# A change to a kernel

A Trainium2 kernel in Tile. Each change is traced through the code before it is run; then its result is given, and at the end why.

## The inputs

From the reference program:

~~~python
D_MODEL = 1024
BATCH = 1
SEQ = 512
DEPTH = 2
N_EVEN = (DEPTH + 1) // 2
N_ODD = DEPTH // 2
MLA_HEADS = 8
MLA_Q_RANK = 384
MLA_KV_RANK = 256
MLA_NOPE = 64
MLA_ROPE = 32
MLA_V = 64
MLA_QK = MLA_NOPE + MLA_ROPE
Q_BLOCK = 128
RET_HEADS = 8
RET_DK = 64
RET_DV = 64
RET_CHUNK = 128
RET_DECAY_BASE = 5.0
GLA_HEADS = 4
GLA_DK = 128
GLA_DV = 256
GLA_GATE_RANK = 16
GLA_TAU = 16.0
GLA_CHUNK = 64
D_FF = 2816
CONV_W = 3
ROPE_THETA = 10000.0
EPS = 1e-6
EVEN_SPLIT = (MLA_Q_RANK, MLA_KV_RANK, MLA_ROPE,
              RET_HEADS * RET_DK, RET_HEADS * RET_DK, RET_HEADS * RET_DV, RET_HEADS * RET_DV)
EVEN_IN = MLA_Q_RANK + MLA_KV_RANK + MLA_ROPE + 2 * RET_HEADS * RET_DK + 2 * RET_HEADS * RET_DV
EVEN_OUT = MLA_HEADS * MLA_V + RET_HEADS * RET_DV
ODD_SPLIT = (GLA_HEADS * GLA_DK, GLA_HEADS * GLA_DK, GLA_HEADS * GLA_DV, GLA_HEADS * GLA_DV,
             GLA_GATE_RANK, GLA_GATE_RANK)
ODD_OUT = GLA_HEADS * GLA_DV
D_MIX = D_MODEL
FOX_HEADS = 8
N_GROUPS = 4
def setup_inputs(seed=0):
    out = dict(first_inputs(seed))
    for name, value in second_inputs(seed + 1).items():
        if name != "x":
            out[name + "_2"] = value
    return out
def setup_inputs(seed=0):
    import zlib
    import numpy as np
    out = dict(_drawn_inputs(seed))
    spreads = {}
    factors = {'mla_q_norm': 8.0,
     'mla_kv_norm': 8.0,
     'mla_q_head_norm': 8.0,
     'mla_k_head_norm': 8.0,
     'ret_out_norm': 13.175,
     'gla_b_gate_fwd': 2.996,
     'gla_b_gate_bwd': 3.142,
     'gla_out_norm': 12.255,
     'ffn_conv_b': 2.75,
     's5_a_re_2': 64.0,
     's5_a_im_2': 31.928,
     's5_log_dt_2': 36.304,
     's5_b_re_2': 45.888,
     's5_b_im_2': 49.872,
     's5_c_re_2': 48.296,
     's5_c_im_2': 51.496,
     's5_b_glu_2': 200.0,
     'mlstm_conv_b_2': 48.455,
     'mlstm_i_bias_2': 64.0,
     'moe_b_group_2': 27.109,
     'moe_b_expert_2': 27.149,
     'ffn_norm': 4.205}
    for name, (base, spread) in spreads.items():
        noise = np.random.default_rng([zlib.crc32(name.encode()), seed]).standard_normal(out[name].shape)
        drawn = base * np.exp(spread * noise) if base else spread * noise
        out[name] = jnp.asarray(drawn.astype(out[name].dtype))
    for name, factor in factors.items():
        out[name] = (out[name] * factor).astype(out[name].dtype)
    return out
~~~

## The kernel

This version passes the check below. Parts that the changes do not touch are left out, as marked.

~~~python
# ... lines 1 to 5 stand in the diff
from concourse import mybir
F32 = mybir.dt.float32
F32R = mybir.dt.float32r
BF16 = mybir.dt.bfloat16
I32 = mybir.dt.int32
ACT = mybir.ActivationFunctionType
ALU = mybir.AluOpType
AX = mybir.AxisListType
PSUM = bass.MemoryType.PSUM
P = 128
S = 512
# ... lines 17 to 20 left out
class Ctx:
    def __init__(self, tc, ctx):
        self.tc, self.nc = tc, tc.nc
        nc = tc.nc
        E = ctx.enter_context
        self.gconst = self.const = E(tc.tile_pool(name="gconst", bufs=1))
        self.res = E(tc.tile_pool(name="res", bufs=8))
        self.rings = [(E(tc.tile_pool(name="wp", bufs=2)), 2, 2)]
# ... lines 29 to 31 left out
        self.ident = self.const.tile([P, P], F32, name="ident")
# ... lines 33 to 37 left out
        self.ps = E(tc.tile_pool(name="ps", bufs=1, space=PSUM))
# ... lines 39 to 41 left out
    def pool(self, stack, name, bufs, **kw):
        return stack.enter_context(self.tc.tile_pool(name=name, bufs=bufs, reuse_waits="tile", **kw))
# ... lines 44 to 59 left out
        self.const, self.small = (self.pool(self.phases, name + n, i, side="right") for n, i in (("c", 1), ("s", 2)))
# ... lines 61 to 66 left out
    def u(self, name, shape=None, dt=F32):
        return self.up.tile([P, 512], dt, tag="u", name=name, bufs=self.nu)
    def x(self, name):
        return self.res.tile([P, 512], F32, tag="x", name=name, bufs=8)
    def h(self, name):
        return self.res.tile([P, 512], F32, tag="h", name=name, bufs=4)
# ... lines 73 to 75 left out
        return self.ps.tile([P, 512], F32, tag=tag, name=tag, bufs=2)
    def mm(self):
        return self.bank("mm")
    def tr(self):
        return self.bank("tr")
    def sm(self):
        return self.bank("sm")
    def sc(self):
        return self.bank("sc")
    def load(self, src, bufs=1, eng=None):
        if isinstance(src, Packed):
            return src.ap
        self.nl += 1
        t = self.const.tile(list(src.shape), src.dtype, name=f"c{self.nl}")
        (eng or self.nc.scalar).dma_start(t, src)
        return t
# ... lines 92 to 97 left out
    def wraw(self, name):
        pool, br, _ = self.rings[-1]
        return pool.tile([P, 2048], F32, tag="wraw", name=name, bufs=br)
    def weight(self, src, n, eng=None, parts=3):
        nc = self.nc
        pool, br, bh = self.rings[self.nw % len(self.rings)]
        raw = pool.tile([P, 2048], F32, tag="wraw", name="wraw", bufs=br)
        nc.sync.dma_start(raw[:, :n], src)
        hi = pool.tile([P, 2048], F32R, tag="whi", name="whi", bufs=bh)
# ... lines 107 to 138 left out
        for _ in range(3):
# ... lines 140 to 143 left out
    def copy(self, out, in_):
        self.nc2 += 1
        if self.nc2 % 2 or not self.turns:
            self.nc.scalar.activation(out=out, in_=in_, func=ACT.Copy)
        else:
            self.nc.vector.tensor_copy(out=out, in_=in_)
# ... lines 150 to 172 left out
        ps = self.sm()
# ... lines 174 to 177 left out
        V, ps = self.nc.vector, self.colsum(acc)
        r, v, a = (self.small.tile([P, 4], F32, tag="rms" + i, name="rms" + i) for i in "rva")
        self.nc.scalar.activation(out=r, in_=ps, func=ACT.Sqrt, scale=1.0 / n, bias=self.eps(eps))
        V.tensor_scalar(out=v, in0=ps, scalar1=-0.5 / n, scalar2=-0.5 * eps, op0=ALU.mult, op1=ALU.add)
        V.reciprocal(out=r, in_=r)
        V.tensor_tensor(out=a, in0=r, in1=r, op=ALU.mult)
        V.tensor_tensor(out=a, in0=a, in1=v, op=ALU.mult)
        V.scalar_tensor_tensor(out=r, in0=a, scalar=1.5, in1=r, op0=ALU.add, op1=ALU.mult)
# ... lines 186 to 192 left out
        ps = self.tr()
        nc.tensor.matmul(ps, self.ones, d, start=True, stop=True)
# ... lines 195 to 206 left out
def weave(*parts):
    live = [[g, n, 0] for g, n in parts]
    while live:
        p = min(live, key=lambda p: p[2] / p[1])
        p[2] += 1
        try:
            next(p[0])
        except StopIteration:
            live.remove(p)
def chain(*gens):
    for g in gens:
        yield from g
def split_g(K, xT, g):
    xh, xl = [], []
    for k in range(8):
        h, l = K.ur("xh"), K.ur("xl")
        K.split_into(h, l, xT[k], g[:, k:k + 1])
        xh.append(h)
        xl.append(l)
    return xh, xl
def norm_cols(K, xT):
    acc = K.u("acc")
    for k in range(8):
        K.sumsq_add(acc, xT[k], k == 0)
    return K.rms_cols(acc, 1024, 1e-6)
def norm_split(K, xT, g):
    acc = K.u("acc")
    for k in range(7):
        K.sumsq_add(acc, xT[k], k == 0)
# ... lines 236 to 252 stand in the diff
            pg, pv = K.mm(), K.sc()
            for c, ps in ((0, pg), (1, pv)):
                for k in range(8):
                    K.mm3(ps, wh[:, k, c, :], wl[:, k, c, :], xh[k], xl[k], k == 0, k == 7)
            gt = K.u("gt")
            nc.vector.tensor_tensor(out=gt, in0=pg, in1=rb, op=ALU.mult)
            y = K.u("y")
            nc.scalar.activation(out=y, in_=gt, func=ACT.Identity, scale=cw[:, f, 1:2], bias=cb[:, f:f + 1])
            nc.vector.scalar_tensor_tensor(out=y[:, 1:512], in0=gt[:, 0:511], scalar=cw[:, f, 0:1], in1=y[:, 1:512],
                                           op0=ALU.mult, op1=ALU.add)
            nc.vector.scalar_tensor_tensor(out=y[:, 0:511], in0=gt[:, 1:512], scalar=cw[:, f, 2:3], in1=y[:, 0:511],
                                           op0=ALU.mult, op1=ALU.add)
            nc.scalar.activation(out=y, in_=y, func=ACT.Silu)
            v = K.u("v")
            nc.vector.tensor_tensor(out=v, in0=pv, in1=rb, op=ALU.mult)
            nc.vector.tensor_tensor(out=v, in0=v, in1=y, op=ALU.mult)
            h, l = (K.small.tile([P, 512], F32R, tag="hh", name=n, bufs=NH) if j < NH // 2 else K.ur(n) for n in ("hh", "hl"))
            K.split_into(h, l, v)
            hh.append(h)
            hl.append(l)
        for d in range(8):
            wh, wl = K.weight(w_down[half, d], 1408)
            wh = wh[:, :1408].rearrange("p (k n) -> p k n", k=11)
            wl = wl[:, :1408].rearrange("p (k n) -> p k n", k=11)
            ps = (K.mm, K.sc)[d % 2]()
# ... lines 278 to 283 stand in the diff
    return np.ascontiguousarray(w.reshape(2, 11, P, 8, P).transpose(0, 3, 2, 1, 4)).reshape(2, 8, P, 1408)
def lay_col(v):
    return np.ascontiguousarray(v.reshape(-1, P).T)
TWO_PI_1 = 6.28125
TWO_PI_2 = float(np.float32(2.0 * np.pi - 6.28125))
INV_2PI = float(np.float32(1.0 / (2.0 * np.pi)))
PI_IN = 3.1415925
def sincos(K, sin, cos, ang, tmp):
# ... lines 292 to 300 left out
    nc.scalar.activation(out=cos, in_=ab, func=ACT.Sin, scale=-1.0, bias=K.eps(float(np.float32(np.pi / 2)))[0:ab.shape[0]])
def rope_tables(K, pos, inv):
    nc = K.nc
    c = K.const
    p = K.load(pos)
# ... lines 306 to 320 left out
        ps = K.mm()
# ... lines 322 to 331 left out
        ps = K.mm()[:, :n]
# ... lines 333 to 337 left out
    ps = K.mm()[:n]
# ... lines 339 to 341 left out
def bc(ap, n):
    return ap.unsqueeze(2).to_broadcast([ap.shape[0], ap.shape[1], n])
def layer0(K, xT, A, late):
# ... lines 345 to 347 left out
    small = K.small
    AD, MU, SU = ALU.add, ALU.mult, ALU.subtract
    V, G = nc.vector, nc.gpsimd
# ... lines 351 to 353 left out
    V.tensor_scalar(out=go, in0=K.load(A["ret_norm"]), scalar1=0.5, scalar2=None, op0=MU)
# ... lines 355 to 362 left out
    V.tensor_copy(out=rc, in_=rc0)
# ... lines 364 to 367 left out
    def low_rank():
        for j in range(5):
            ps, = proj_T(K, A["w_c"][j] if j else w_c0, 1, 8, xh, xl)
            h, l = K.ur("ch"), K.ur("cl")
            gg = gq[:, j:j + 1] if j < 3 else gkv[:, j - 3:j - 2]
# ... lines 373 to 377 left out
        V.tensor_copy(out=krT, in_=proj_few(K, A["w_kr"], 32, xh, xl))
    low = low_rank()
    for _ in range(2):
# ... lines 381 to 419 left out
    V.tensor_scalar(out=rtab[1], in0=rtab[0], scalar1=0.125, scalar2=None, op0=MU)
    rqT, rkT, rv = ([K.u("rT") for _ in range(4)] for _ in range(3))
    for _ in chain(ret_rows(0, rqT), ret_rows(1, rkT), ret_values()):
# ... lines 423 to 427 left out
    V.tensor_scalar(out=sr, in0=y, scalar1=1.0 / 9, scalar2=1.0 / 8, op0=MU, op1=AD)
    for i in range(7, 0, -1):
        V.tensor_tensor(out=sr, in0=sr, in1=y, op=MU)
        V.tensor_scalar(out=sr, in0=sr, scalar1=1.0 / i, scalar2=None, op0=AD)
    V.tensor_tensor(out=sr, in0=sr, in1=y, op=MU)
    V.tensor_scalar(out=sr, in0=sr, scalar1=-1.0, scalar2=None, op0=MU)
    V.tensor_scalar(out=un, in0=y, scalar1=-1.0, scalar2=1.0, op0=MU, op1=AD)
    V.tensor_scalar(out=un, in0=un, scalar1=1e-19, scalar2=None, op0=ALU.max)
    nc.scalar.activation(out=lg, in_=un, func=ACT.Ln)
    V.tensor_scalar(out=msk, in0=y, scalar1=0.0625, scalar2=None, op0=ALU.is_lt)
    V.copy_predicated(lg, msk, sr)
    it = small.tile([P, 896], I32, tag="D", name="it")
    G.iota(it, pattern=[[1, 896]], base=-384, channel_multiplier=-1)
    dp, dm = c.tile([P, 896], F32, name="dp"), c.tile([P, 896], F32, name="dm")
    G.tensor_scalar(out=dp, in0=it, scalar1=0.0, scalar2=None, op0=ALU.max)
    G.tensor_scalar(out=dm, in0=it, scalar1=-1.0, scalar2=0.0, op0=MU, op1=ALU.max)
# ... lines 444 to 450 left out
    def retention():
        for pair in range(4):
            Ds = []
            for h in (2 * pair, 2 * pair + 1):
                D = small.tile([P, 896], F32, tag="D", name="D")
# ... lines 456 to 489 left out
        ps = K.colsum(acc)
        v, r2 = small.tile([P, 4], F32, tag="sv", name="sv"), small.tile([P, 4], F32, tag="sr2", name="sr2")
        o = c.tile([P, 4], F32, name="s" + nm)
        V.tensor_tensor(out=r2, in0=rc, in1=rc, op=MU)
        V.tensor_tensor(out=v, in0=ps, in1=r2, op=MU)
        V.tensor_scalar(out=v, in0=v, scalar1=1.0 / n, scalar2=1e-6, op0=MU, op1=AD)
        r = K.rsqrt(v, 4, nm)
        V.tensor_tensor(out=o, in0=r, in1=rc, op=MU)
# ... lines 498 to 501 left out
    V.tensor_tensor(out=gqk, in0=ghq[:, 0:64], in1=ghk[:, 0:64], op=MU)
    qC, qS, kC, kS = (c.tile([P, 4, 2, 16], F32, name=n) for n in ("qC", "qS", "kC", "kS"))
    for C, Sn, gh in ((qC, qS, ghq), (kC, kS, ghk)):
# ... lines 505 to 508 left out
    pr = K.sm()
# ... lines 510 to 513 left out
    V.tensor_tensor(out=k3, in0=pr[:, :128].rearrange("p (t n) -> p t n", n=32), in1=bc(rc, 32), op=MU)
    ssr = c.tile([P, 4], F32, name="ssr")
    tk = small.tile([P, 4, 32], F32, tag="tk", name="tk", bufs=1)
    V.tensor_tensor(out=tk, in0=k3, in1=k3, op=MU)
    V.tensor_reduce(out=ssr, in_=tk, axis=AX.X, op=AD)
    kr = c.tile([P, 4, 2, 16], F32, name="kr")
    ta, tb = small.tile([P, 4, 2, 16], F32, tag="ta", name="ta", bufs=1), small.tile([P, 4, 2, 16], F32, tag="tb", name="tb", bufs=1)
    V.tensor_tensor(out=ta, in0=krr, in1=kC, op=MU)
    V.tensor_tensor(out=tb, in0=krr, in1=kS, op=MU)
    V.tensor_tensor(out=kr[:, :, 0], in0=ta[:, :, 0], in1=tb[:, :, 1], op=SU)
    V.tensor_tensor(out=kr[:, :, 1], in0=ta[:, :, 1], in1=tb[:, :, 0], op=AD)
    sk2, s22 = c.tile([P, 4], F32, name="sk2"), c.tile([P, 4], F32, name="s22")
    V.tensor_tensor(out=sk2, in0=sk, in1=sk, op=MU)
    V.tensor_tensor(out=s22, in0=sq, in1=sq, op=MU)
# ... lines 528 to 541 left out
        for t, ps in proj_N(K, A["w_ukv"][b], 512, ckh, ckl):
# ... lines 543 to 550 left out
        V.tensor_tensor(out=sn, in0=sn, in1=bc(sk2, 4), op=MU)
        V.tensor_tensor(out=sn, in0=sn, in1=bc(ssr, 4), op=AD)
        nf = sn.rearrange("p t h -> p (t h)")
        V.tensor_scalar(out=nf, in0=nf, scalar1=1.0 / 96, scalar2=1e-6, op0=MU, op1=AD)
        r = K.rsqrt(nf, 16, "rk").rearrange("p (t h) -> p t h", h=4)
        V.tensor_tensor(out=r2, in0=r, in1=bc(sk, 4), op=MU)
# ... lines 557 to 563 left out
        for t, ps in proj_N(K, A["w_uq"][b], 384, cqh, cql):
# ... lines 565 to 579 left out
        V.tensor_tensor(out=scq, in0=ssq, in1=bc(s22, 4), op=MU)
        sf = scq.rearrange("p t h -> p (t h)")
        V.tensor_scalar(out=sf, in0=sf, scalar1=1.0 / 96, scalar2=1e-6, op0=MU, op1=AD)
        r = K.rsqrt(sf, 16, "scq")
        V.scalar_tensor_tensor(out=scq, in0=r.rearrange("p (t h) -> p t h", h=4), scalar=96.0 ** -0.5, in1=bc(sq, 4), op0=MU, op1=MU)
        scf[b], scn[b] = sf, c.tile([P, 16], F32, name=f"scn{b}")
        V.tensor_scalar(out=scn[b], in0=sf, scalar1=-1.0, scalar2=None, op0=MU)
    def scores(pair, t, i, den):
        h, b = 2 * pair + i, pair // 2
        ps = K.sc()
        nc.tensor.matmul(ps, qT[h][:96, t * P:(t + 1) * P], kT[h][:96, :], start=True, stop=True)
        mx = small.tile([P, 1], F32, tag="mx", name="mx", bufs=4)
        V.tensor_reduce(out=mx, in_=ps, axis=AX.X, op=ALU.max)
        i = t * 4 + h % 4
        V.tensor_scalar(out=mx, in0=mx, scalar1=scn[b][:, i:i + 1], scalar2=None, op0=MU)
# ... lines 595 to 599 left out
    for _ in attention(K, scores, lambda t: 4, vN, ah, al):
        pass
    for _ in out(0):
        pass
def attention(K, scores, blocks, vN, ah, al, result=None):
# ... lines 605 to 613 left out
        K.nc.vector.reciprocal(out=r, in_=r)
        K.nc.vector.tensor_scalar(out=pm[u][:, :n], in0=pm[u][:, :n], scalar1=r, scalar2=None, op0=ALU.mult)
# ... lines 616 to 622 left out
    def values(u):
        pair, t, _ = units[u]
        if u % 8 == 0:
            po[pair] = K.sm()
        n = blocks(t)
        for k in range(n):
            for i in range(2):
                h = 2 * pair + i
                nc.tensor.matmul(po[pair][i * 64:i * 64 + 64, t * P:(t + 1) * P], vN[k][:, h * 64:h * 64 + 64],
                                 PT[u + i][:, k * P:(k + 1) * P], start=k == 0, stop=k == n - 1)
        if u % 8 == 6:
            ah[pair], al[pair] = result(), result()
            K.split_into(ah[pair], al[pair], po[pair])
# ... lines 636 to 647 left out
        for d, ps in enumerate(proj_T(K, w[b], 4, 4, ah, al)):
# ... lines 649 to 674 left out
def layer1(K, xT, A):
    nc = K.nc
    K.phase("l1")
    c, small, V, G = K.const, K.small, nc.vector, nc.gpsimd
    AD, MU, SU = ALU.add, ALU.mult, ALU.subtract
    g = K.load(A["mix_g1"])
    go = c.tile([P, 8], F32, name="go")
    V.tensor_scalar(out=go, in0=K.load(A["gla_norm"]), scalar1=0.5, scalar2=None, op0=MU)
# ... lines 683 to 702 left out
    V.tensor_copy(out=rc, in_=rc0)
# ... lines 704 to 706 left out
    def queries_keys(h):
        qk[h] = []
        for i, ps in enumerate(proj_T(K, A["w_gqk"][h], 2, 8, xh, xl)):
            t = (K.h if i == 0 else K.u)("gqk")
            V.scalar_tensor_tensor(out=t, in0=ps, scalar=128.0 ** -0.5 if i == 0 else 1.0, in1=rb, op0=MU, op1=MU)
            qk[h].append(t)
            yield
    v = {}
    def values(h):
        v[h] = [None] * 4
        for t, ps in proj_N(K, A["w_gv"][h], 256, xh, xl):
            if t % 2 == 0:
                o = K.u("gv")
            v[h][t] = o[:, t % 2 * 256:t % 2 * 256 + 256]
            nc.scalar.activation(out=v[h][t], in_=ps, func=ACT.Copy, scale=rc[:, t:t + 1])
            yield
# ... lines 723 to 760 left out
    def decays(h, d):
# ... lines 762 to 795 left out
        for n, p in enumerate([0, 1, 2] if d == 0 else [3, 2, 1]):
            st = K.sm()
# ... lines 798 to 806 left out
    def outputs(h):
# ... lines 808 to 823 left out
        for p in range(4):
            if p % 2 == 0:
                pos.append(K.sc())
            o, cs = pos[p // 2][:, half(p)], slice(p * P, p * P + P)
# ... lines 828 to 833 left out
        s2, rv = K.u("s2"), small.tile([P, 4], F32, tag="gv", name="gv")
# ... lines 835 to 895 left out
def to_N(K, xT, h):
    for b in range(2):
        for t in range(4):
            pt = K.tr()
            for j in range(4):
                K.nc.tensor.transpose(pt[:, j * P:(j + 1) * P], xT[b * 4 + j][:, t * P:(t + 1) * P], K.ident)
            h[t][b] = (K.h, K.x)[b]("hN")
            K.copy(h[t][b], pt)
            yield
# ... lines 905 to 934 left out
def cmul(eng, o_re, o_im, a, b, t1, t2, conj=False):
    eng.tensor_tensor(out=t1, in0=a[0], in1=b[0], op=ALU.mult)
    eng.tensor_tensor(out=t2, in0=a[1], in1=b[1], op=ALU.mult)
    eng.tensor_tensor(out=o_re, in0=t1, in1=t2, op=ALU.add if conj else ALU.subtract)
    eng.tensor_tensor(out=t1, in0=a[0], in1=b[1], op=ALU.mult)
    eng.tensor_tensor(out=t2, in0=a[1], in1=b[0], op=ALU.mult)
    eng.tensor_tensor(out=o_im, in0=t1, in1=t2, op=ALU.subtract if conj else ALU.add)
def cmul_stack(eng, outs, a, b, t1, t2, conj=False):
    ops = (ALU.add, ALU.subtract) if conj else (ALU.subtract, ALU.add)
    for i in range(2):
        eng.tensor_tensor(out=t1, in0=a[0], in1=b[i], op=ALU.mult)
        eng.tensor_tensor(out=t2, in0=a[1], in1=b[1 - i], op=ALU.mult)
        for par in range(2):
            r = slice(par * 64, par * 64 + 64)
# ... lines 949 to 960 stand in the diff
    V.tensor_tensor(out=th, in0=aim, in1=dt, op=MU)
    mag, em1 = exp_acc(K, x, "mag")
# ... lines 963 to 968 stand in the diff
    V.tensor_tensor(out=PW[:, 0, 1], in0=mag, in1=cs, op=MU)
    V.tensor_tensor(out=PW[:, 1, 1], in0=mag, in1=sn, op=MU)
# ... lines 971 to 976 stand in the diff
    V.scalar_tensor_tensor(out=nr, in0=nr, scalar=-2.0, in1=t1, op0=MU, op1=AD)
    V.tensor_tensor(out=den, in0=are, in1=are, op=MU)
    V.tensor_tensor(out=t1, in0=aim, in1=aim, op=MU)
    V.tensor_tensor(out=den, in0=den, in1=t1, op=AD)
    V.reciprocal(out=den, in_=den)
# ... lines 982 to 1020 stand in the diff
        V.tensor_copy(out=bbS[par][0:64], in_=bbr[r])
        V.tensor_copy(out=bbS[par][64:128], in_=bbi[r])
# ... lines 1023 to 1047 stand in the diff
        for j in range(8):
            g = b * 8 + j
            for r in range(2):
                rr = slice(r * 64, r * 64 + 64)
                nc.tensor.matmul(ps[rr, j * 64:(j + 1) * 64], uc[g // 16][:, g % 16, :], K.ident[:, r::2], start=True, stop=True)
        o = K.u("U")
        K.copy(o, ps)
        U.append(o)
        yield
    Ug = lambda g: U[g // 8][:, (g % 8) * 64:(g % 8) * 64 + 64]
    Hs = []
    f = lambda x: x.rearrange("p a b -> p (a b)")
    for half in range(2):
        prs = slice(half * 8, half * 8 + 8)
        pv = []
        for i in range(2):
            ps = K.sc()
            for j in range(8):
                pair = half * 8 + j
                for par in range(2):
                    w = Wt[pair // 4][i]
                    nc.tensor.matmul(ps[par * 64:par * 64 + 64, j * 64:(j + 1) * 64],
                                     w[:, (pair % 4) * P + par * 64:(pair % 4) * P + par * 64 + 64], Ug(2 * pair + par),
                                     start=True, stop=True)
            pv.append(ps)
            yield
        er, ei = f(Er[:, prs]), f(Ei[:, prs])
        vr, vi, t1, t2 = K.u("vr"), K.u("vi"), K.u("vt1"), K.u("vt2")
        cmul(V, vr, vi, (er, ei), (pv[0], pv[1]), t1, t2, conj=True)
        r0 = f(R0[half])
# ... lines 1078 to 1082 left out
        for h in hs:
            V.memset(h3(h)[:, :, 0:1], 0.0)
        s = slice(0, 63)
        cmul_stack(V, [h3(h)[:, :, 1:64] for h in hs], (h3(er)[:, :, s], h3(ei)[:, :, s]), (h3(gr)[:, :, s], h3(gi)[:, :, s]),
# ... lines 1087 to 1142 stand in the diff
        for q in range(2):
            ps = K.mm()
            for g4 in range(4):
                for half in range(2):
                    g = b * 16 + half * 8 + q * 4 + g4
                    pair, par = g // 2, g % 2
                    o = ps[half * 64:half * 64 + 64, g4 * P:(g4 + 1) * P]
                    nc.tensor.matmul(o, Ug(g), T[g // 8][:, g % 8, :], start=True, stop=False)
                    nc.tensor.matmul(o, Hs[pair // 8][par][:, (pair % 8) * 64:(pair % 8) * 64 + 64],
                                     CP[pair // 4][par][:, (pair % 4) * P:(pair % 4) * P + P], start=False, stop=True)
            for tt in range(2):
                K.copy(Ys[tt].rearrange("p (t g c) -> p t g c", t=4, g=8)[:, :, q * 4:q * 4 + 4, :],
                       ps.rearrange("p (g t c) -> p t g c", g=4, t=8)[:, tt * 4:tt * 4 + 4])
            yield
        for tt in range(2):
            pt = K.tr()
            for i in range(4):
                nc.tensor.transpose(pt[:, i * P:(i + 1) * P], Ys[tt][:, i * P:(i + 1) * P], K.ident)
            for half in range(2):
                nc.scalar.activation(out=yT[2 * b + half].rearrange("p (n t) -> p t n", t=8)[:, tt * 4:tt * 4 + 4],
# ... lines 1163 to 1202 left out
def ln_stats(K, z):
    nc, small = K.nc, K.small
    V = nc.vector
    st = small.tile([P, 2, 6], F32, tag="lnst", name="lnst")
# ... lines 1207 to 1209 left out
    V.bn_aggr(out=mv, in_=st)
# ... lines 1211 to 1226 left out
        nc.vector.tensor_tensor(out=z[i], in0=z[i], in1=g[i], op=ALU.mult)
        (last or nc.gpsimd).tensor_tensor(out=z[i], in0=z[i], in1=b[i], op=ALU.add)
def load_rows(K, src, tiles=None):
    o = tiles or [K.u("lnr") for _ in range(2)]
# ... lines 1231 to 1237 stand in the diff
    AD, MU = ALU.add, ALU.mult
    idb = c.tile([P, P], BF16, name="idb")
    V.tensor_copy(out=idb, in_=K.ident)
    cm = c.tile([P, P], BF16, name="cm")
    V.memset(cm, 0.0)
    G.affine_select(out=cm, in_=cm, pattern=[[-1, P]], compare_op=ALU.is_ge, fill=NEG, base=0, channel_multiplier=1)
    idr = c.tile([8, 8], F32R, name="idr")
    V.tensor_copy(out=idr, in_=K.ident[:8, :8])
    xh, xl = [], []
    for k in range(8):
        h_, l_ = K.ur("xh"), K.ur("xl")
        K.split_into(h_, l_, xT[k])
        xh.append(h_)
        xl.append(l_)
    uc = [k4(K, "uc").rearrange("p (g n) -> p g n", g=16) for _ in range(2)]
    qT, kT, vN = [], [], []
    cTh, cTl = (c.tile([8, 512], F32R, name=n) for n in ("cTh", "cTl"))
    def inputs():
        xa = [[x_.rearrange("p (m a) -> p a m", a=4) for x_ in xs] for xs in (xh, xl)]
        for b in range(2):
            wh, wl = (w.rearrange("p (k n) -> p k n", k=8) for w in K.weight(A["w_u"][b], 2048))
            for a in range(4):
                ps = K.mm()[:, :256]
                for k in range(8):
                    K.mm3(ps, xa[0][k][:, a], xa[1][k][:, a], wh[:, k, :], wl[:, k, :], k == 0, k == 7)
                K.copy(uc[b][:, :, a * 16:(a + 1) * 16], ps.rearrange("p (g c) -> p g c", c=16))
                yield
    def queries_keys():
        for o, w in ((qT, "w_fq"), (kT, "w_fk")):
            for b in range(2):
                for ps in proj_T(K, A[w][b], 2, 8, xh, xl):
                    t = K.u("fqk")
                    K.copy(t, ps)
                    o.append(t)
                    yield
    def forget():
        ls, z = log_forget(K, proj_few(K, A["w_f"], 8, xh, xl)[:8], K.load(A["fox_fb"])[:8], 8)
        V.tensor_tensor_scan(out=z, data0=z, data1=ls, initial=0.0, op0=AD, op1=AD)
        V.tensor_scalar(out=z, in0=z, scalar1=-8.0, scalar2=None, op0=MU)
        K.split_into(cTh, cTl, z)
        yield
    def values():
        for b in range(2):
            for t, ps in proj_N(K, A["w_fv"][b], 256, xh, xl):
                if b == 0:
                    vN.append(K.x("fv"))
                K.copy(vN[t][:, b * 256:(b + 1) * 256], ps)
                yield
    ah, al = [None] * 8, [None] * 8
    yT = []
# ... lines 1288 to 1307 left out
    def glu():
        bgl = c.tile([P, 4], F32, name="bgl")
        V.tensor_scalar(out=bgl, in0=K.load(A["b_glu"]), scalar1=0.5, scalar2=None, op0=MU)
        yh, yl = [], []
        for k in range(4):
            h_, l_ = K.ur("yh"), K.ur("yl")
            K.split_into(h_, l_, yT[k])
            yh.append(h_)
            yl.append(l_)
        for b in range(2):
            for i, ps in enumerate(proj_T(K, A["w_glu"][b], 2, 4, yh, yl)):
# ... lines 1319 to 1321 left out
                V.scalar_tensor_tensor(out=z, in0=z, scalar=1.0, in1=yT[j], op0=AD, op1=MU)
                ah[4 + j], al[4 + j] = K.ur("ah"), K.ur("al")
                K.split_into(ah[4 + j], al[4 + j], z, 0.5)
# ... lines 1325 to 1332 stand in the diff
        if not spare:
            t = k4(K, "ah", F32R)
            spare.extend((t[:, 512:], t[:, :512]))
        return spare.pop()
    weave((attention(K, scores, lambda t: t + 1, vN, ah, al, result), 37),
          (chain(outputs, glu(), out_proj(K, hN, w_out[1], ah, al, 4)), 30))
    ws = [K.weight(w, 2048) for w in w_out[0]]
    g, b = ([t[:, :512], t[:, 512:]] for t in (k4(K, "g"), k4(K, "b")))
    expert_pools(K, "m0", 7)
    for x, src in ((g, gb[0]), (b, gb[1])):
        load_rows(K, src, x)
    parts, choose, R = route()
    out_proj_ln(K, hN, ws, ah, al, 0, g, b, *parts)
    choose()
    return R
def prep2(z):
    w = z["even_w_in_2"][0]
    ph = lambda a: np.ascontiguousarray(a.reshape(16, 2, 64, -1).transpose(1, 2, 0, 3)).reshape(P, -1)
    rep = np.ascontiguousarray(np.broadcast_to(z["s5_log_dt_2"][0][:, None], (32, 64)))
    return dict(
# ... lines 1353 to 1356 left out
        s5_br=ph(z["s5_b_re_2"][0]), s5_bi=ph(z["s5_b_im_2"][0]),
        s5_cr=ph(z["s5_c_re_2"][0].transpose(0, 2, 1)), s5_ci=ph(z["s5_c_im_2"][0].transpose(0, 2, 1)),
        s5_d=np.ascontiguousarray(z["s5_d_2"][0].T), w_glu=lay_T(z["s5_w_glu_2"][0], 2), b_glu=lay_col(z["s5_b_glu_2"][0]))
NE = 16
BIG = 1.0e30
OOB = 8192.0
CAP = 128
NR = 4
def expert_pools(K, name, units):
    K.span(name, units, keep=True)
    K.ring(name, 2, 3)
def router(K, hN, A, D, tag):
    nc, c, small = K.nc, K.const, K.small
    V, G = nc.vector, nc.gpsimd
# ... lines 1371 to 1382 left out
    wr, br, ws = c.tile([P, 8, 20], F32, name=tag + "wg"), c.tile([P, 20], F32, name=tag + "bg"), c.tile([P, 20], F32, name=tag + "ws")
# ... lines 1384 to 1392 left out
    def tile(t):
        hT = []
        for i in range(2):
            pt = K.tr()
            for j in range(4):
                nc.tensor.transpose(pt[:, j * P:(j + 1) * P], hN[t][i][:, j * P:(j + 1) * P], K.ident)
            hT.append(K.u("hT"))
            K.copy(hT[i], pt)
        o = state[t] = K.sm()[:, :20]
        for k in range(8):
            nc.tensor.matmul(o, hT[k // 4][:, k % 4 * P:k % 4 * P + P], wr[:, k], start=k == 0, stop=k == 7)
# ... lines 1404 to 1412 left out
    R = dict(rank=keep("rank", [P, 8]), rhs=keep("rhs", [P, 8, 2, 16], BF16), idx=keep("idx", [P, 16], I32), row=keep("row", [P, 8], I32), eb=keep("eb", [P, 8]),
# ... lines 1414 to 1417 left out
    def first_max(x, mx, oh, m):
        wide = lambda a: a.to_broadcast(list(x.shape))
# ... lines 1420 to 1424 left out
    def choose():
# ... lines 1426 to 1434 left out
        E = c.tile([P, 2, 4, 16], F32, name=tag + "E")
# ... lines 1436 to 1498 left out
def experts(K, hN, A, D, R, rows, tag):
    nc, tc, small = K.nc, K.tc, K.small
    V, G = nc.vector, nc.gpsimd
    idx = R["idx"]
    def load(e, i):
        eng = G if (i == 2 or e < 2) and e < NE - 1 else V
        return K.weight(A[tag + ("_w_gate", "_w_up", "_w_down")[i]][e], 2048, eng, 4 if e < 4 else 1 if e < NE - 1 else 2)
    gb = [load_rows(K, r, [K.x("lnr") for _ in range(2)]) for r in rows]
# ... lines 1507 to 1557 left out
    for e in range(NE + 1):
        if e < NE:
            W = [load(e, i) for i in range(3)]
# ... lines 1561 to 1648 left out
def prep_moe(z, l):
    wr = np.concatenate([z["moe_w_group_2"][l], z["moe_w_expert_2"][l].transpose(1, 0, 2).reshape(1024, 16)], 1)
    return dict(
        wr=lay_N(wr, 1)[0], br=rows(np.concatenate([z["moe_b_group_2"][l], z["moe_b_expert_2"][l].reshape(-1)])),
        w_gate=np.stack([lay_N(w, 1)[0] for w in z["moe_w_gate_2"][l]]), w_up=np.stack([lay_N(w, 1)[0] for w in z["moe_w_up_2"][l]]),
        w_down=np.stack([lay_N(w, 1)[0] for w in z["moe_w_down_2"][l]]))
def prep_const():
    ar = lambda n: np.arange(n, dtype=np.float32)
    return dict(iota=rows(ar(P)), pcol=ar(P).reshape(P, 1), tokb=rows(np.tile(ar(4) * P - OOB, 2)), eb=rows(ar(NE) * P))
def layer3(K, hN, A, w_out, gb, tokens, expert_pools, route):
    nc = K.nc
    V, G = nc.vector, nc.gpsimd
# ... lines 1661 to 1667 left out
    def values(c):
        ws = [[w.rearrange("p (k n) -> p k n", k=8) for w in K.weight(A["w_mv"][2 * c + i], 2048)] for i in range(2)]
        for t in range(4):
            s = slice(t * P, (t + 1) * P)
            for i, (wh, wl) in enumerate(ws):
                ps = (K.mm, K.sc)[i]()[:, :256]
                for k in range(8):
                    K.mm3(ps, xh[k][:, s], xl[k][:, s], wh[:, k, :], wl[:, k, :], k == 0, k == 7)
                h = 4 * c + 2 * i
                nc.scalar.activation(out=v[:, t, h:h + 2, 0:128], in_=ps.rearrange("p (h d) -> p h d", d=P), func=ACT.Copy)
            yield
# ... lines 1679 to 1697 left out
    def gates():
        ps, ib = proj_few(K, A["w_if"], 40, xh, xl), K.load(A["if_b"])
        ls, z = log_forget(K, ps[32:40], ib[32:40], 8)
        m, st = K.u("mM")[:8], K.u("mst")[:40]
# ... lines 1702 to 1714 left out
    def queries_keys(h):
        for j, ps in enumerate(proj_T(K, A["w_mqk"][h], 2, 8, xh, xl)):
            i = 8 * j + h
            y = K.u("mqk")
            nc.scalar.activation(out=y, in_=ps, func=ACT.Identity, scale=cw[:, i, 3:4], bias=cb[:, i:i + 1])
            for d in range(1, 4):
                V.scalar_tensor_tensor(out=y[:, d:], in0=ps[:, :512 - d], scalar=cw[:, i, 3 - d:4 - d], in1=y[:, d:], op0=MU, op1=AD)
            K.silu2(y)
            qk.append(y)
            yield
# ... lines 1725 to 1731 left out
    def head(h):
# ... lines 1733 to 1741 left out
        W = [K.u("W") for _ in range(3)]
        Ws = [W[0], W[1][:, :384], W[2][:, :256], W[1][:, 384:]]
# ... lines 1744 to 1800 left out
def prep3(z):
# ... lines 1802 to 1805 left out
    return dict(
# ... lines 1807 to 1810 left out
PACKS = (
    (("mix_g", 8), ("q_norm", 3), ("kv_norm", 2), ("inv", 48), ("q_head", 96), ("k_head", 96), ("theta", 16), ("ret_norm", 4)),
    (("f0_g", 8), ("f0_cw", 66), ("f0_cb", 22), ("mix_g1", 8), ("gla_norm", 8), ("b_gate", 8), ("f1_g", 8), ("f1_cw", 66),
     ("f1_cb", 22), ("fox_fb", 1), ("s5_are", 16), ("s5_aim", 16), ("s5_ldt", 16), ("b_glu", 4), ("m0_wr", 160), ("m0_br", 20),
# ... lines 1815 to 1817 left out
def unpack(K, A, i):
    n = A[f"pk{i}"].shape[1]
    t = K.gconst.tile([P, n], F32, name=f"pk{i}")
# ... lines 1821 to 1824 left out
        o += w
def program(tc, A, out):
    nc = tc.nc
# ... lines 1828 to 1834 stand in the diff
        K.span("a", 42)
        layer0(K, xT, A, lambda: unpack(K, A, 1))
        K.start_turns(1, 0)
        ffn(K, xT, A["f0_up"], A["f0_cw"], A["f0_cb"], A["f0_down"], A["f0_g"], "f0")
# ... lines 1839 to 1849 stand in the diff
        Xs, gb = experts(K, hN, A, D, R, lns[3], "m1")
        for t in combine(K, hN, D, R, Xs, gb):
            for i in range(2):
                nc.sync.dma_start(out[t * P:(t + 1) * P, i * 512:(i + 1) * 512], hN[t][i])
        K.close()
def prep(z):
    z = {n: np.asarray(a) for n, a in z.items()}
    a = dict(xT=np.ascontiguousarray(z["x"][0].T.reshape(8, P, 512).transpose(1, 0, 2)))
    a.update(prep0(z))
    a.update(prep1(z))
    a.update(prep2(z))
    a.update(prep3(z))
    a.update(prep_const())
    for l in range(2):
# ... lines 1864 to 1869 left out
        for n, v in prep_moe(z, l).items():
            a[f"m{l}_{n}"] = v
# ... lines 1872 to 1891 left out
~~~

## The check

Each version is built for the chip and then run in the instruction-level simulator with its race detector on. The run must end, and the outputs must be finite and agree with the reference within bounds. A version can fail by a data race, a semaphore race, a deadlock, NaN or inf, wrong values, a read of memory that it has not written, or a refusal by the build. The simulator fills memory that was never written with NaN and refuses most reads of bytes that still belong to an earlier tile. Tile gives a tile its slot at its first write; tiles of one tag take their slots in the order in which the code first writes them, while other ready work may be reordered; a deadlock over slots is found when the kernel is built.

## Change 1, to the kernel above

~~~diff
--- before.py
+++ after.py
@@ -1,5 +1,4 @@
 from contextlib import ExitStack
-from itertools import islice
 import numpy as np
 import concourse.bass as bass
 import concourse.tile as tile
@@ -236,17 +235,19 @@
     xs = split_g(K, xT, g)
     K.sumsq_add(acc, xT[7], False)
     return *xs, K.rms_cols(acc, 1024, 1e-6)
-def ffn(K, xT, w_up, conv_w, conv_b, w_down, norm_g, tag):
+def ffn(K, xT, w_up, conv_w, conv_b, w_down, norm_g, tag, beside=None):
     nc = K.nc
     K.phase(tag)
     g, cb = K.load(norm_g), K.load(conv_b)
     cw = K.load(conv_w).rearrange("p (f c) -> p f c", c=3)
     xh, xl, rc = norm_split(K, xT, g)
     rb = K.row_bcast(rc, "rb")
+    beside = beside() if beside else iter(())
     for half in range(2):
         hh, hl = [], []
         for j in range(11):
             f = half * 11 + j
+            next(beside, None)
             wh, wl = K.weight(w_up[f], 2048, nc.gpsimd if f < 2 else None)
             wh = wh.rearrange("p (k c n) -> p k c n", k=8, c=2)
             wl = wl.rearrange("p (k c n) -> p k c n", k=8, c=2)
@@ -278,6 +279,8 @@
             for k in range(11):
                 K.mm3(ps, wh[:, k, :], wl[:, k, :], hh[k], hl[k], k == 0, k == 10)
             nc.vector.tensor_tensor(out=xT[d], in0=xT[d], in1=ps, op=ALU.add)
+    for _ in beside:
+        pass
 def lay_up(w):
     return np.ascontiguousarray(w.reshape(8, P, 2, 22, P).transpose(3, 1, 0, 2, 4)).reshape(22, P, 2048)
 def lay_down(w):
@@ -949,12 +952,18 @@
             eng.tensor_tensor(out=outs[par][i * 64:i * 64 + 64], in0=t1[r], in1=t2[r], op=ops[i])
 def k4(K, name, dt=F32):
     return K.const.tile([P, 1024], dt, tag="k4", name=name, bufs=6)
-def s5_states(K, A, uc, S):
+def s5_params(K, A, D):
     nc = K.nc
     V, G, c, small = nc.vector, nc.gpsimd, K.const, K.small
     AD, MU, SU = ALU.add, ALU.mult, ALU.subtract
     are, aim, ldt = K.load(A["s5_are"]), K.load(A["s5_aim"]), K.load(A["s5_ldt"])
     t = lambda n, dt=F32: small.tile([P, 16], dt, tag="sv" + n, name=n, bufs=1)
+    work = lambda n: small.tile([P, 512], F32, tag="sw", name=n, bufs=6)
+    two = lambda x: (x[:, :256], x[:, 256:])
+    v3 = lambda a: a.rearrange("p (a b) -> p a b", b=16)
+    (br, bi), (cr, cn) = two(K.h("br")), two(K.h("cr"))
+    for o, n in ((br, "s5_br"), (bi, "s5_bi"), (cr, "s5_cr"), (cn, "s5_ci")):
+        nc.scalar.dma_start(o, A[n])
     dt, _ = exp_acc(K, ldt, "dt")
     x, th, t1, t2 = t("x"), t("th"), t("t1"), t("t2")
     V.tensor_tensor(out=x, in0=are, in1=dt, op=MU)
@@ -963,6 +972,12 @@
     sn, cs, hs = t("sn"), t("cs"), t("hs")
     sincos(K, sn, cs, th, (t("ki", I32), t("kf"), t("ab")))
     nc.scalar.activation(out=hs, in_=th, func=ACT.Sin, scale=0.5)
+    zero = work("zero")
+    G.memset(zero, 0.0)
+    for quad in range(4):
+        for i in range(2):
+            nc.sync.dma_start(D["t"][quad, :, 4 * i:4 * i + 4], zero.rearrange("p (a b) -> p a b", b=P))
+    yield
     PW = c.tile([P, 2, 9, 16], F32, name="PW")
     V.memset(PW[:, 0, 0], 1.0)
     V.memset(PW[:, 1, 0], 0.0)
@@ -971,6 +986,7 @@
     l1 = (PW[:, 0, 1], PW[:, 1, 1])
     for j in range(2, 9):
         cmul(V, PW[:, 0, j], PW[:, 1, j], l1, (PW[:, 0, j - 1], PW[:, 1, j - 1]), t1, t2)
+    yield
     nr, zr, zi, den = t("nr"), t("zr"), t("zi"), t("den")
     V.tensor_tensor(out=nr, in0=hs, in1=hs, op=MU)
     V.tensor_tensor(out=t1, in0=em1, in1=cs, op=MU)
@@ -982,39 +998,37 @@
     cmul(V, zr, zi, (are, aim), (nr, l1[1]), t1, t2, conj=True)
     V.tensor_tensor(out=zr, in0=zr, in1=den, op=MU)
     V.tensor_tensor(out=zi, in0=zi, in1=den, op=MU)
-    m8, ph = t("m8"), c.tile([P, 2, 16], F32, name="ph")
+    m8, ph = K.m8, (t("ph0"), t("ph1"))
     V.tensor_tensor(out=m8, in0=mag, in1=mag, op=MU)
     V.tensor_tensor(out=m8, in0=m8, in1=m8, op=MU)
     V.tensor_tensor(out=m8, in0=m8, in1=m8, op=MU)
     pr, pi = cs, sn
     for i in range(3):
-        nr_, ni_ = (ph[:, 0], ph[:, 1]) if i == 2 else (t(f"pr{i}"), t(f"pi{i}"))
+        nr_, ni_ = ph if i == 2 else (t(f"pr{i}"), t(f"pi{i}"))
         V.tensor_tensor(out=t1, in0=pr, in1=pr, op=MU)
         V.tensor_tensor(out=t2, in0=pi, in1=pi, op=MU)
         V.tensor_tensor(out=nr_, in0=t1, in1=t2, op=SU)
         V.scalar_tensor_tensor(out=ni_, in0=pr, scalar=2.0, in1=pi, op0=MU, op1=MU)
         pr, pi = nr_, ni_
-    Er, Ei = (k4(K, n).rearrange("p (a b) -> p a b", a=16) for n in ("Er", "Ei"))
-    T1, T2 = K.u("e1").rearrange("p (a b) -> p a b", a=16), K.u("e2").rearrange("p (a b) -> p a b", a=16)
-    V.tensor_copy(out=Er[:, :, 0], in_=ph[:, 0])
-    V.tensor_copy(out=Ei[:, :, 0], in_=ph[:, 1])
-    L = 1
-    while L < 64:
-        b = tuple(E[:, :, L - 1:L].to_broadcast([P, 16, L]) for E in (Er, Ei))
-        cmul(V, Er[:, :, L:2 * L], Ei[:, :, L:2 * L], (Er[:, :, 0:L], Ei[:, :, 0:L]), b, T1[:, :, :L], T2[:, :, :L])
-        L *= 2
-    R0 = [K.u("R0").rearrange("p (a b) -> p a b", b=64) for _ in range(2)]
-    for i in range(2):
-        V.tensor_copy(out=R0[i], in_=bc(m8[:, i * 8:i * 8 + 8], 64))
-        V.memset(R0[i][:, :, 0:1], 0.0)
-    br, bi = K.u("br")[:, :256], K.u("bi")[:, :256]
-    nc.scalar.dma_start(br, A["s5_br"])
-    nc.scalar.dma_start(bi, A["s5_bi"])
-    v3 = lambda a: a.rearrange("p (a b) -> p a b", b=16)
-    bb, bs = K.u("bb"), K.u("bs")
+    yield
+    T1, T2 = (x.rearrange("p (a b) -> p a b", a=8) for x in two(work("et")))
+    for hf in range(2):
+        prs = slice(hf * 8, hf * 8 + 8)
+        Er, Ei = (work(n).rearrange("p (a b) -> p a b", a=8) for n in ("Er", "Ei"))
+        V.tensor_copy(out=Er[:, :, 0], in_=ph[0][:, prs])
+        V.tensor_copy(out=Ei[:, :, 0], in_=ph[1][:, prs])
+        L = 1
+        while L < 64:
+            b = tuple(E[:, :, L - 1:L].to_broadcast([P, 8, L]) for E in (Er, Ei))
+            cmul(V, Er[:, :, L:2 * L], Ei[:, :, L:2 * L], (Er[:, :, 0:L], Ei[:, :, 0:L]), b, T1[:, :, :L], T2[:, :, :L])
+            L *= 2
+        for n, E in (("er", Er), ("ei", Ei)):
+            nc.sync.dma_start(D[n][:, prs], E)
+        yield
+    bb, bs = K.h("bb"), K.h("bs")
     bbr, bbi = v3(bb[:, 0:256]), v3(bb[:, 256:512])
     bbS = [v3(bs[:, i * 256:i * 256 + 256]) for i in range(2)]
-    s1, s2 = K.u("s1")[:, :256], K.u("s2")[:, :256]
+    s1, s2 = two(work("s1"))
     cmul(V, bbr, bbi, (bc(zr, 16), bc(zi, 16)), (v3(br), v3(bi)), v3(s1), v3(s2))
     for par in range(2):
         r = slice(par * 64, par * 64 + 64)
@@ -1023,25 +1037,67 @@
     yield
     wide = lambda a: a.to_broadcast([P, 4, 8, 16])
     PWv = PW.rearrange("p i s a -> p i a s")
-    Wt = []
-    Ws = []
+    x4 = lambda w: w.rearrange("p (a s c) -> p a s c", a=4, s=8)
     for quad in range(4):
         prs = slice(quad * 4, quad * 4 + 4)
-        Ws.append([K.u("Wr"), K.u("Wi")])
-        x4 = lambda w: w.rearrange("p (a s c) -> p a s c", a=4, s=8)
+        Ws = [work("Wr"), work("Wi")]
         pw = tuple(wide(PWv[:, i, prs, 7::-1].unsqueeze(3)) for i in range(2))
-        cmul(V, *(x4(w) for w in Ws[quad]), pw, tuple(wide(b[:, prs].unsqueeze(2)) for b in (bbr, bbi)), x4(K.u("a1")), x4(K.u("a2")))
+        cmul((G, V)[quad % 2], *(x4(w) for w in Ws), pw, tuple(wide(b[:, prs].unsqueeze(2)) for b in (bbr, bbi)), x4(work("a1")), x4(work("a2")))
         yield
-    for quad in range(4):
-        out = []
-        for w in Ws[quad]:
+        for i, w in enumerate(Ws):
             pt = K.sm()
             for j in range(4):
                 nc.tensor.transpose(pt[:, j * P:(j + 1) * P], w[:, j * P:(j + 1) * P], K.ident)
-            o = K.u("Wt")
+            o = work("Wt")
             K.copy(o, pt)
-            out.append(o)
-        Wt.append(out)
+            nc.sync.dma_start(D["wt"][quad, :, i], o)
+    V.tensor_scalar(out=cn, in0=cn, scalar1=-1.0, scalar2=None, op0=MU)
+    cs_ = K.h("cs")
+    cS = [v3(cs_[:, i * 256:i * 256 + 256]) for i in range(2)]
+    for par in range(2):
+        r = slice(par * 64, par * 64 + 64)
+        V.tensor_copy(out=cS[par][0:64], in_=v3(cr)[r])
+        V.tensor_copy(out=cS[par][64:128], in_=v3(cn)[r])
+    dcol = K.load(A["s5_d"])
+    dg = small.tile([16, 8, 16], F32, tag="dg", name="dg", bufs=1)
+    for quad in range(4):
+        prs = slice(quad * 4, quad * 4 + 4)
+        CP = [work("CP0"), work("CP1")]
+        pw = tuple(wide(PWv[:, i, prs, 1:9].unsqueeze(3)) for i in range(2))
+        cmul_stack((G, V)[quad % 2], [x4(w) for w in CP], pw, tuple(wide(v3(b)[:, prs].unsqueeze(2)) for b in (cr, cn)), x4(work("a1")), x4(work("a2")),
+                   conj=True)
+        for par in range(2):
+            nc.sync.dma_start(D["cp"][quad, :, par], CP[par])
+        yield
+        Kc = small.tile([16, 8, P], F32, tag="Kc", name="Kc", bufs=1)
+        for par in range(2):
+            ps = K.sm()
+            for pair in range(4):
+                pg = quad * 4 + pair
+                o = ps[0:16, pair * P:(pair + 1) * P]
+                nc.tensor.matmul(o[:, 0:16], bbS[par][:, pg], cS[par][:, pg], start=True, stop=True)
+                nc.tensor.matmul(o[:, 16:128], bbS[par][:, pg], CP[par][:, pair * P:pair * P + 112], start=True, stop=True)
+            K.copy(Kc[:, par::2, :], ps[0:16, :].rearrange("p (a b) -> p a b", b=P))
+        V.tensor_tensor(out=dg, in0=K.ident[0:16, 0:16].unsqueeze(1).to_broadcast([16, 8, 16]), in1=bc(dcol[:, quad * 8:quad * 8 + 8], 16), op=MU)
+        V.tensor_tensor(out=Kc[:, :, 0:16], in0=Kc[:, :, 0:16], in1=dg, op=AD)
+        for s in range(8):
+            nc.sync.dma_start(D["t"][quad, s * 16:s * 16 + 16, :, s * 16:P], Kc[:, :, 0:P - s * 16])
+        yield
+def s5_states(K, D, uc, S):
+    nc = K.nc
+    V = nc.vector
+    Wt = []
+    for quad in range(4):
+        Wt.append([K.u("Wt"), K.u("Wt")])
+        for i in range(2):
+            nc.sync.dma_start(Wt[quad][i], D["wt"][quad, :, i])
+    Er, Ei = (k4(K, n).rearrange("p (a b) -> p a b", a=16) for n in ("Er", "Ei"))
+    nc.sync.dma_start(Er, D["er"])
+    nc.sync.dma_start(Ei, D["ei"])
+    R0 = [K.u("R0").rearrange("p (a b) -> p a b", b=64) for _ in range(2)]
+    for i in range(2):
+        V.tensor_copy(out=R0[i], in_=bc(K.m8[:, i * 8:i * 8 + 8], 64))
+        V.memset(R0[i][:, :, 0:1], 0.0)
     U = []
     for b in range(4):
         ps = K.sc()
@@ -1087,56 +1143,17 @@
                    h3(t1)[:, :, s], h3(t2)[:, :, s])
         Hs.append(hs)
         yield
-    S.update(PW=PW, bbS=bbS, Ug=Ug, Hs=Hs)
-def s5_outputs(K, A, S, yT):
+    S.update(Ug=Ug, Hs=Hs)
+def s5_outputs(K, D, S, yT):
     nc = K.nc
-    V, G, c, small = nc.vector, nc.gpsimd, K.const, K.small
-    AD, MU = ALU.add, ALU.mult
-    PW, bbS, Ug, Hs = (S[n] for n in ("PW", "bbS", "Ug", "Hs"))
-    v3 = lambda a: a.rearrange("p (a b) -> p a b", b=16)
-    x4 = lambda w: w.rearrange("p (a s c) -> p a s c", a=4, s=8)
-    wide = lambda a: a.to_broadcast([P, 4, 8, 16])
-    PWv = PW.rearrange("p i s a -> p i a s")
-    cr, cn = K.u("cr")[:, :256], K.u("cn")[:, :256]
-    nc.scalar.dma_start(cr, A["s5_cr"])
-    nc.scalar.dma_start(cn, A["s5_ci"])
-    V.tensor_scalar(out=cn, in0=cn, scalar1=-1.0, scalar2=None, op0=MU)
-    cs_ = K.u("cs")
-    cS = [v3(cs_[:, i * 256:i * 256 + 256]) for i in range(2)]
-    for par in range(2):
-        r = slice(par * 64, par * 64 + 64)
-        V.tensor_copy(out=cS[par][0:64], in_=v3(cr)[r])
-        V.tensor_copy(out=cS[par][64:128], in_=v3(cn)[r])
-    CP = []
+    Ug, Hs = S["Ug"], S["Hs"]
+    CP, T = [], []
     for quad in range(4):
-        prs = slice(quad * 4, quad * 4 + 4)
-        C = [K.u("CP0"), K.u("CP1")]
-        pw = tuple(wide(PWv[:, i, prs, 1:9].unsqueeze(3)) for i in range(2))
-        cmul_stack((G, V)[quad % 2], [x4(w) for w in C], pw, tuple(wide(v3(b)[:, prs].unsqueeze(2)) for b in (cr, cn)), x4(K.u("a1")), x4(K.u("a2")),
-                   conj=True)
-        CP.append(C)
-        yield
-    dcol = K.load(A["s5_d"])
-    T = []
-    for quad in range(4):
+        CP.append([K.u("CP0"), K.u("CP1")])
+        for par in range(2):
+            nc.sync.dma_start(CP[quad][par], D["cp"][quad, :, par])
         T.append(k4(K, "T").rearrange("p (g n) -> p g n", g=8))
-        G.memset(T[quad], 0.0)
-        Kc = small.tile([16, 8, P], F32, tag="Kc", name="Kc", bufs=2)
-        for par in range(2):
-            ps = K.mm()
-            for pair in range(4):
-                pg = quad * 4 + pair
-                o = ps[0:16, pair * P:(pair + 1) * P]
-                nc.tensor.matmul(o[:, 0:16], bbS[par][:, pg], cS[par][:, pg], start=True, stop=True)
-                nc.tensor.matmul(o[:, 16:128], bbS[par][:, pg], CP[quad][par][:, pair * P:pair * P + 112], start=True, stop=True)
-            K.copy(Kc[:, par::2, :], ps[0:16, :].rearrange("p (a b) -> p a b", b=P))
-        for g in range(8):
-            gg = quad * 8 + g
-            V.scalar_tensor_tensor(out=Kc[:, g, 0:16], in0=K.ident[0:16, 0:16], scalar=dcol[:, gg:gg + 1], in1=Kc[:, g, 0:16],
-                                   op0=MU, op1=AD)
-        for s in range(8):
-            nc.sync.dma_start(T[quad][s * 16:s * 16 + 16, :, s * 16:P], Kc[:, :, 0:P - s * 16])
-        yield
+        nc.sync.dma_start(T[quad], D["t"][quad])
     for b in range(2):
         yT += [K.u("yT") for _ in range(2)]
         Ys = [K.u("Ys0"), K.u("Ys1")]
@@ -1231,7 +1248,7 @@
     for i, t in enumerate(o):
         K.nc.scalar.dma_start(t, src[i * 512:(i + 1) * 512].unsqueeze(0).to_broadcast([P, 512]))
     return o
-def layer2(K, xT, A, w_out, gb, hN, expert_pools, route):
+def layer2(K, xT, A, D, w_out, gb, hN, expert_pools, route):
     nc = K.nc
     K.phase("x0")
     V, G, c, small = nc.vector, nc.gpsimd, K.const, K.small
@@ -1325,8 +1342,10 @@
                 yield
     st = {}
     K.turns = False
-    outputs = s5_outputs(K, A, st, yT)
-    weave((chain(s5_states(K, A, uc, st), islice(outputs, 8)), 22), (chain(inputs(), forget(), to_N(K, xT, hN), values(), queries_keys()), 33))
+    outputs = s5_outputs(K, D, st, yT)
+    for _ in inputs():
+        pass
+    weave((s5_states(K, D, uc, st), 11), (chain(forget(), values(), to_N(K, xT, hN), queries_keys()), 25))
     K.turns = True
     spare = []
     def result():
@@ -1828,7 +1847,9 @@
     with ExitStack() as ctx:
         K = Ctx(tc, ctx)
         dram = ctx.enter_context(tc.tile_pool(name="dram", bufs=1, space=bass.MemoryType.DRAM))
-        D = dict(x=dram.tile([512, 1024], F32, name="dx"), y=dram.tile([NE * P, 1024], F32, name="dy"))
+        D = dict(x=dram.tile([512, 1024], F32, name="dx"), y=dram.tile([NE * P, 1024], F32, name="dy"),
+                 er=dram.tile([P, 16, 64], F32, name="der"), ei=dram.tile([P, 16, 64], F32, name="dei"), wt=dram.tile([4, P, 2, 512], F32, name="dwt"),
+                 cp=dram.tile([4, P, 2, 512], F32, name="dcp"), t=dram.tile([4, P, 8, P], F32, name="dt"))
         A = dict(A)
         unpack(K, A, 0)
         xT = [K.x("xT") for _ in range(8)]
@@ -1839,11 +1860,12 @@
         K.start_turns(0, 0)
         layer1(K, xT, A)
         K.start_turns(1, 0)
-        ffn(K, xT, A["f1_up"], A["f1_cw"], A["f1_cb"], A["f1_down"], A["f1_g"], "f1")
+        K.m8 = K.gconst.tile([P, 16], F32, name="m8")
+        ffn(K, xT, A["f1_up"], A["f1_cw"], A["f1_cb"], A["f1_down"], A["f1_g"], "f1", lambda: s5_params(K, A, D))
         hN = [[None, None] for _ in range(4)]
         lns = [(A["ln_g"][i], A["ln_b"][i]) for i in range(4)]
         K.start_turns(0, 1)
-        R = layer2(K, xT, A, A["x0_out"], lns[0], hN, expert_pools, lambda: router(K, hN, A, D, "m0"))
+        R = layer2(K, xT, A, D, A["x0_out"], lns[0], hN, expert_pools, lambda: router(K, hN, A, D, "m0"))
         Xs, gb = experts(K, hN, A, D, R, lns[1], "m0")
         tokens = combine(K, hN, D, R, Xs, gb)
         R = layer3(K, hN, A, A["x1_out"], lns[2], tokens, expert_pools, lambda: router(K, hN, A, D, "m1"))
~~~

### Trace

**Step 1. Hunks in order.**
- The `islice` import goes.
- `ffn` gains `beside`: one `next` per `j` over two halves of 11 trips, and a drain loop at the end.
- `s5_states` splits. `s5_params(K, A, D)` uses tag `sw` (6 bufs of [P,512]), tag `h`, `PW`, `K.m8`, `sm` banks, and DRAM tiles `er`, `ei`, `wt`, `cp`, `t`.
- `s5_states` and `s5_outputs` now load from DRAM into `u` and `k4` tiles.
- `layer2` takes `D`, runs `inputs()` alone, then weaves `s5_states` with `chain(forget(), values(), to_N(K, xT, hN), queries_keys())`. The old order was `inputs(), forget(), to_N, values, queries_keys`.
- `program` adds DRAM tiles and `K.m8`.

**Step 2. DRAM shapes and order.** Zero fill: `D["t"][quad, :, 4 * i:4 * i + 4]` is [128,4,128], and `zero` viewed `(a b)`, b=128, matches. Two values of i cover all 8 groups. Strips: s=0 writes rows 0..15, columns 0..127; s=7 writes rows 112..127, columns 112..127, from `Kc[:, :, 0:16]`. Reading `D["t"][quad]` as [P,8,P] fits `T[quad]`. The strips overlap the zero fill, so they need ordering. Both go through the pool tile `dram.tile([4, P, 8, P])`, whose accesses are tracked as write-after-write, and the reads as read-after-write. The Trainium skill says two DMAs through one engine are not ordered without the completion semaphore; here the tracked dependence supplies that wait.

**Step 3. Every byte read is written?** `er`/`ei`: hf=0 writes rows 0..7 and hf=1 rows 8..15 of the 16. `wt`: 4 quads by i=0,1. `cp`: 4 quads by par=0,1. `K.m8` is created before `ffn` and written by three multiplies. The generator is drained by `for _ in beside`, so all writes are traced before layer 2 reads. That closes it.

**Step 4. Tag `sw`, six slots.** First-write order: `zero`, then Er, Ei, `et`, Er, Ei, `s1`, then per quad a1, a2, Wr, Wi, Wt, Wt, later a1, a2, CP0, CP1. At `s1` the seventh tile takes the slot of `zero`, whose readers are eight DMAs needing nothing later. In a quad, six are live at most; the next a1 can take the slot of the previous a1, already finished. No circle there.

**Step 5. Tag `h`, four slots.** Order: br, cr, bb, bs, cs. `cs` is fifth and needs br's slot; br's last reader is the `cmul` forming `bbr, bbi`, which precedes it. Later `to_N` puts four hN tiles in `h`; by then the params tiles have their last readers inside `ffn`. No fault.

**Step 6. Engine operands.** `cmul((G, V)[quad % 2], ...)` now puts the W product on GpSimd for quads 0 and 2. All operands are SBUF tiles (PW, bbr, a1, a2, Wr, Wi), so no PSUM reaches GpSimd. The `dg` product reads `K.ident[0:16, 0:16]` and `dcol`, both starting at partition 0, with shape [16,8,16]. Legal.

**Step 7. Tag `k4`, six slots.** First writes: uc, uc, Er, Ei, T0, T1, T2, T3, then the `ah` tiles, then g and b. T2 and T3 need two of uc/Er/Ei, whose readers are in `s5_states`, traced earlier. Closed.

**Step 8. Tag `x`, the reordered chain.** `K.x` has `bufs=8`. `xT = [K.x("xT") for _ in range(8)]` occupies all eight, and `ffn` updates them in place through `out=xT[d]`. In layer 2 the remaining printed readers of xT are the splits and `to_N`, which transposes `xT[b * 4 + j]`. New x tiles are four `fv` (`vN.append(K.x("fv"))`) and four hN with b=1 (`(K.h, K.x)[b]("hN")`).

Old order, by hand: `to_N` b=0 reads xT[0..3] for t=0..3 and writes four `h` tiles; xT[0..3] are then free. b=1, t=0..3 writes four x tiles into those slots. After t=3, xT[4..7] are free and `fv` takes them. It closed exactly.

New order: `fv` 0..3 come first in the tag. Does that stop `fv` for ever? At its first copy no x slot is free, but `to_N` b=0 uses only `tr` banks and `h`, so ready work can pass it. Its four trips finish, xT[0..3] free, and `fv` 0..3 take those four slots. Being earlier in the tag, they must get them before any hN x tile.

**Step 9. The b=1 trips.** The slots now hold fv0..fv3 and xT[4..7].
- t=0 transposes xT[4..7] into `pt` bank 1; its copy needs an x slot, and none is free.
- t=1 fills `pt` bank 2; its copy waits behind t=0 in the tag.
- t=2 calls `K.tr()`; `bank` gives `bufs=2`, and both banks still await their copies.

Can xT[4..7] be released? Each of the four is read by every t, t=2 and t=3 included, and those transposes need a `tr` bank. Can an `fv` be released? It is `vN`, read by `attention` in matmuls such as `vN[k][:, h * 64:h * 64 + 64]`. Attention also needs qT and kT, and it may run for some units, but vN[0] is read up to the last units (`pair` 3, since `blocks(t)` always includes k=0).

**Step 10. Could attention finish first?** Its last pair would have to be complete to free vN[0..3], since every pair reads each vN[k] at t ≥ k. Later `tr` tiles, including the transposes that `s5_outputs` takes with `pt = K.tr()`, queue behind the blocked t=2 tile in that tag. So yT cannot be formed while the block stands. T slots of `k4` are released only through those outputs, whereas `result()` needs a `k4` tile for each pair: after four T tiles only two of six slots are left, which serve pairs 0 and 1. Pair 2 then waits on T. T is read only by matmuls into `mm`, so part of that path may advance, but its copies end in Ys tiles, two per b, read by transposes in `tr`; b=1 needs T[2] and T[3] with new Ys. The attention transposes are in left-out lines, so their bank is not shown. The printed claims alone leave no release in view for hN t=0.

**Step 11. Weighing.** Steps 2 to 7 yield nothing. Step 8 exchanges two users of a full tag, and step 9 gives a circle: hN x tile → xT[4..7] → t=2 transpose → `tr` bank → copy of t=0 → hN x tile. It does not depend on timing, because slot order within the tag is the code's order. The expected outcome is a deadlock over slots, found when the kernel is built.

Verdict before the run: it deadlocks (chance of passing: 6 in 100).

### Result

The version deadlocked.

~~~text
DeadlockException: Deadlock detected!
Tile hN_12023 (needed by I-12024, InstActivation from kernel.py::146) is waiting for a slot of tag 'x' of pool 'res' (bufs=8); all of that tag's slots are held by fv_11702, fv_11729, fv_11775, fv_11802, xT_89, xT_90, xT_91, xT_92.
Tile tr_12058 (needed by I-12059, InstMatmult from kernel.py::904) is waiting for a slot of tag 'tr' (without tag= or offset=, a tile's tag is its name) of pool 'ps' (bufs=2); all of that tag's slots are held by tr_12018, tr_12051.
Tile whi_12959 (needed by I-12961, InstActivation from kernel.py::111) is waiting for a slot of tag 'whi' (without tag= or offset=, a tile's tag is its name) of pool 'wp' (bufs=2); all of that tag's slots are held by whi_12755, whi_12871.
Tile wraw_13494 (needed by I-13495, InstDMACopy from kernel.py::104) is waiting for a slot of tag 'wraw' (without tag= or offset=, a tile's tag is its name) of pool 'wp' (bufs=2); all of that tag's slots are held by wraw_12957, wraw_13131.
Tile sc_12585 (needed by I-12586, InstMatmult from kernel.py::1316) is waiting for a slot of tag 'sc' (without tag= or offset=, a tile's tag is its name) of pool 'ps' (bufs=2); all of that tag's slots are held by sc_12510, sc_12533.
If the tiles on a line above must be live at the same time, raise bufs= for their tag or give some of them another tag.
  line 1910, in kernel: with tile.TileContext(nc, schedule_with_timeline_sim=True) as tc:
~~~

## Trying a fix

Step 9 found it: hN_12023 is trip t=0's copy, refused a slot of x by four fv and xT_89 to xT_92; tr_12058 is t=2's transpose, behind tr_12018 and tr_12051. The reordered chain must again put to_N before values.

~~~diff
--- before.py
+++ after.py
@@ -1346,5 +1346,5 @@
     for _ in inputs():
         pass
-    weave((s5_states(K, D, uc, st), 11), (chain(forget(), values(), to_N(K, xT, hN), queries_keys()), 25))
+    weave((s5_states(K, D, uc, st), 11), (chain(forget(), to_N(K, xT, hN), values(), queries_keys()), 25))
     K.turns = True
     spare = []
~~~

The b=0 trips release xT[0..3], whose slots take the four b=1 hN tiles; the last b=1 transpose then releases xT[4..7] for fv. No count grows, and the weave still has 11 and 25 yields. The h slots that to_N needs are last read by the parameter work inside ffn. What remains is a hidden fault: the u count is left out, and no DRAM value has yet been simulated. The message lists no wait on u, sw or k4, which favours passing. Chance of passing: 88 in 100.

The patched version passed the check.

The run confirms that restoring `to_N` before `values()` breaks the slot circle and that this check finds no second fault behind it; it was not a run on a chip. The patch cures the fault and gives up only the swapped order; `inputs()` ahead of the weave and the work beside `ffn` stay. The cause's "must again put" is too strong: two more `x` slots, if they fit, would also break the circle. The 11 in the try is the number passed to `weave`, not a count of yields: the printed lines of `s5_states` yield ten times, four for `U` and three for each `half`.

## Why change 1 failed

The rule is the check's: tiles of one tag are first written in the order in which the code writes them, so a later tile cannot pass an earlier one to a free slot. Before the change `to_N` stood ahead of `values()`. The slots that its b=0 trips freed went to its own b=1 tiles, so each `tr` bank could drain before `fv` asked for anything.

On a chip. The build stops while the instructions are being ordered, so no program exists and nothing reaches a chip.

The trace in hindsight. Steps 8 and 9 decided it, and they hold. Step 10 is wrong to leave pair 2 waiting on T: T[0] and T[1] are last read by the b=0 matmuls into `mm`, whose copies into Ys come before any `tr` tile of that loop. Those two `k4` slots can therefore free without a `tr` bank and serve pairs 2 and 3. Step 10 also leaves open, as it says, which bank the attention transposes use, since those lines are left out. The message names no wait on `k4`. The patched version shows that the rest of the change, the DRAM strips, the six `sw` slots and the GpSimd products included, passes this check.

To carry over. When generators in a chain are reordered, list the first-write order of each tag they share and run the slots by hand: a full tag whose holders are freed only by later transposes can lock a two-bank PSUM tag.
